# S5 output matmuls: new PSUM placement by state half across two banks, with GELU's read and the GLU weight row order adapted

A Trainium2 kernel in raw Bass, reviewed for correctness before it was run.

## The reference

~~~python
import math
import jax, jax.numpy as jnp
from jax import lax
import numpy as np
D_MODEL = 1024
BATCH = 1
SEQ = 512
DEPTH = 2
N_A_LAYERS = DEPTH // 2
N_B_LAYERS = DEPTH - N_A_LAYERS
S5_GROUP = 16
S5_GROUPS = D_MODEL // S5_GROUP
S5_STATE = 64
DT_MIN = 1e-3
DT_MAX = 1e-1
LAMBDA_RE_MAX = -1e-4
HEAD_DIM = 64
N_Q_HEADS = D_MODEL // HEAD_DIM
N_KV_HEADS = 4
Q_PER_KV = N_Q_HEADS // N_KV_HEADS
WINDOW = 128
BLOCK = 128
D_FF = 4 * D_MODEL
NORM_EPS = 1e-5
kernel_name = "yoco_s5_swa_sink_hybrid"
def rmsnorm(x, g):
    x32 = x.astype(jnp.float32)
    y = x32 * lax.rsqrt(jnp.mean(x32 * x32, axis=-1, keepdims=True) + NORM_EPS)
    return (y * g.astype(jnp.float32)).astype(x.dtype)
def s5_mixer(u, a_re, a_im, log_dt, b_re, b_im, c_re, c_im, d_skip, w_glu, b_glu):
    bsz, seq, _ = u.shape
    f32 = jnp.float32
    u32 = u.astype(f32)
    ug = u32.reshape(bsz, seq, S5_GROUPS, S5_GROUP)
    lam = lax.complex(jnp.minimum(a_re.astype(f32), LAMBDA_RE_MAX), a_im.astype(f32))
    dt = jnp.exp(log_dt.astype(f32))[:, None]
    lam_bar = jnp.exp(lam * dt)
    b_c = lax.complex(b_re.astype(f32), b_im.astype(f32))
    b_bar = ((lam_bar - 1.0) / lam)[:, :, None] * b_c
    bu = lax.complex(jnp.einsum('blgc,gpc->blgp', ug, jnp.real(b_bar)),
                     jnp.einsum('blgc,gpc->blgp', ug, jnp.imag(b_bar)))
    a = jnp.broadcast_to(lam_bar[None, None], (1, seq, S5_GROUPS, S5_STATE))
    def combine(left, right):
        a_l, b_l = left
        a_r, b_r = right
        return a_r * a_l, a_r * b_l + b_r
    _, states = lax.associative_scan(combine, (a, bu), axis=1)
    y = (jnp.einsum('blgp,gcp->blgc', jnp.real(states), c_re.astype(f32))
         - jnp.einsum('blgp,gcp->blgc', jnp.imag(states), c_im.astype(f32)))
    y = y.reshape(bsz, seq, D_MODEL) + d_skip.astype(f32) * u32
    y = jax.nn.gelu(y).astype(u.dtype)
    z = y @ w_glu + b_glu
    val, gate = jnp.split(z, 2, axis=-1)
    return val * jax.nn.sigmoid(gate)
def shared_kv(h, g_kv, w_kv, b_kv):
    bsz, seq, _ = h.shape
    kv = rmsnorm(h, g_kv) @ w_kv + b_kv
    k, v = jnp.split(kv, 2, axis=-1)
    return (k.reshape(bsz, seq, N_KV_HEADS, HEAD_DIM),
            v.reshape(bsz, seq, N_KV_HEADS, HEAD_DIM))
def window_blocks(t, nb):
    bsz = t.shape[0]
    tb = t.reshape(bsz, nb, BLOCK, N_KV_HEADS, HEAD_DIM)
    prev = jnp.concatenate([jnp.zeros_like(tb[:, :1]), tb[:, :-1]], axis=1)
    return jnp.moveaxis(jnp.concatenate([prev, tb], axis=2), 1, 0)
def swa_sink_attention(hn, k, v, w_q, b_q, sinks, w_o, b_o):
    bsz, seq, _ = hn.shape
    nb = seq // BLOCK
    f32 = jnp.float32
    scale = 1.0 / math.sqrt(HEAD_DIM)
    q = (hn @ w_q + b_q).reshape(bsz, nb, BLOCK, N_KV_HEADS, Q_PER_KV, HEAD_DIM)
    q = jnp.moveaxis(q, 1, 0)
    kw = window_blocks(k, nb)
    vw = window_blocks(v, nb)
    qi = jnp.arange(BLOCK)[:, None]
    kj = jnp.arange(2 * BLOCK)[None, :]
    diff = qi + BLOCK - kj
    band = (diff >= 0) & (diff < WINDOW)
    sink = sinks.astype(f32).reshape(N_KV_HEADS, Q_PER_KV)[None, :, :, None]
    def block_fn(args):
        n, qb, kb, vb = args
        s = jnp.einsum('bqkgd,bskd->bkgqs', qb.astype(f32), kb.astype(f32)) * scale
        valid = band & ((n - 1) * BLOCK + kj >= 0)
        s = jnp.where(valid, s, -jnp.inf)
        m = jnp.maximum(jnp.max(s, axis=-1), sink)
        p = jnp.exp(s - m[..., None])
        denom = jnp.sum(p, axis=-1) + jnp.exp(sink - m)
        o = jnp.einsum('bkgqs,bskd->bqkgd', p / denom[..., None], vb.astype(f32))
        return o.astype(hn.dtype)
    o = lax.map(block_fn, (jnp.arange(nb), q, kw, vw))
    o = jnp.moveaxis(o, 0, 1).reshape(bsz, seq, N_Q_HEADS * HEAD_DIM)
    return o @ w_o + b_o
def sq_relu_mlp(h, w_in, w_out):
    return jnp.square(jax.nn.relu(h @ w_in)) @ w_out
def setup_inputs(seed: int = 0) -> dict:
    key = jax.random.key(seed)
    ks = jax.random.split(key, 26)
    f32 = jnp.float32
    nrm = lambda k, shape, s: jax.random.normal(k, shape, f32) * s
    G, P, GC, D = S5_GROUPS, S5_STATE, S5_GROUP, D_MODEL
    HQ = N_Q_HEADS * HEAD_DIM
    HKV = N_KV_HEADS * HEAD_DIM
    x = jax.random.normal(ks[0], (BATCH, SEQ, D), f32)
    norm_mix = 1.0 + nrm(ks[1], (DEPTH, D), 0.02)
    norm_mlp = 1.0 + nrm(ks[2], (DEPTH, D), 0.02)
    norm_kv = 1.0 + nrm(ks[3], (D,), 0.02)
    norm_final = 1.0 + nrm(ks[4], (D,), 0.02)
    s5_a_re = -0.5 + nrm(ks[5], (N_A_LAYERS, G, P), 0.01)
    s5_a_im = (jnp.pi * jnp.arange(P, dtype=f32))[None, None, :] + nrm(ks[6], (N_A_LAYERS, G, P), 0.01)
    s5_log_dt = jax.random.uniform(ks[7], (N_A_LAYERS, G), f32, math.log(DT_MIN), math.log(DT_MAX))
    s5_b_re = nrm(ks[8], (N_A_LAYERS, G, P, GC), (2.0 * GC) ** -0.5)
    s5_b_im = nrm(ks[9], (N_A_LAYERS, G, P, GC), (2.0 * GC) ** -0.5)
    s5_c_re = nrm(ks[10], (N_A_LAYERS, G, GC, P), P ** -0.5)
    s5_c_im = nrm(ks[11], (N_A_LAYERS, G, GC, P), P ** -0.5)
    s5_d = nrm(ks[12], (N_A_LAYERS, D), 1.0)
    s5_w_glu = nrm(ks[13], (N_A_LAYERS, D, 2 * D), D ** -0.5)
    s5_b_glu = nrm(ks[14], (N_A_LAYERS, 2 * D), 0.01)
    w_kv = nrm(ks[15], (D, 2 * HKV), D ** -0.5)
    b_kv = nrm(ks[16], (2 * HKV,), 0.01)
    w_q = nrm(ks[17], (N_B_LAYERS, D, HQ), D ** -0.5)
    b_q = nrm(ks[18], (N_B_LAYERS, HQ), 0.01)
    sinks = nrm(ks[19], (N_B_LAYERS, N_Q_HEADS), 0.5)
    w_o = nrm(ks[20], (N_B_LAYERS, HQ, D), HQ ** -0.5)
    b_o = nrm(ks[21], (N_B_LAYERS, D), 0.01)
    w_mlp_in = nrm(ks[22], (DEPTH, D, D_FF), D ** -0.5)
    w_mlp_out = nrm(ks[23], (DEPTH, D_FF, D), D_FF ** -0.5)
    return {"x": x, "norm_mix": norm_mix, "norm_mlp": norm_mlp, "norm_kv": norm_kv,
            "norm_final": norm_final, "s5_a_re": s5_a_re, "s5_a_im": s5_a_im,
            "s5_log_dt": s5_log_dt, "s5_b_re": s5_b_re, "s5_b_im": s5_b_im,
            "s5_c_re": s5_c_re, "s5_c_im": s5_c_im, "s5_d": s5_d, "s5_w_glu": s5_w_glu,
            "s5_b_glu": s5_b_glu, "w_kv": w_kv, "b_kv": b_kv, "w_q": w_q, "b_q": b_q,
            "sinks": sinks, "w_o": w_o, "b_o": b_o, "w_mlp_in": w_mlp_in,
            "w_mlp_out": w_mlp_out}
def reference(x, norm_mix, norm_mlp, norm_kv, norm_final, s5_a_re, s5_a_im, s5_log_dt,
              s5_b_re, s5_b_im, s5_c_re, s5_c_im, s5_d, s5_w_glu, s5_b_glu, w_kv, b_kv,
              w_q, b_q, sinks, w_o, b_o, w_mlp_in, w_mlp_out):
    h = x
    k = v = None
    for layer in range(DEPTH):
        if layer < N_A_LAYERS:
            hn = rmsnorm(h, norm_mix[layer])
            h = h + s5_mixer(hn, s5_a_re[layer], s5_a_im[layer], s5_log_dt[layer],
                             s5_b_re[layer], s5_b_im[layer], s5_c_re[layer], s5_c_im[layer],
                             s5_d[layer], s5_w_glu[layer], s5_b_glu[layer])
        else:
            if layer == N_A_LAYERS:
                k, v = shared_kv(h, norm_kv, w_kv, b_kv)
            bi = layer - N_A_LAYERS
            hn = rmsnorm(h, norm_mix[layer])
            h = h + swa_sink_attention(hn, k, v, w_q[bi], b_q[bi], sinks[bi], w_o[bi], b_o[bi])
        h = h + sq_relu_mlp(rmsnorm(h, norm_mlp[layer]), w_mlp_in[layer], w_mlp_out[layer])
    return rmsnorm(h, norm_final)
_drawn_inputs = setup_inputs
def setup_inputs(seed=0):
    import zlib
    import numpy as np
    out = dict(_drawn_inputs(seed))
    spreads = {}
    factors = {'norm_mix': 6.371,
     'norm_kv': 8.0,
     'norm_final': 8.074,
     's5_a_re': 64.0,
     's5_b_glu': 8.0,
     'b_kv': 46.775,
     'b_q': 8.0,
     'sinks': 64.0,
     'b_o': 46.278}
    for name, (base, spread) in spreads.items():
        noise = np.random.default_rng([zlib.crc32(name.encode()), seed]).standard_normal(out[name].shape)
        drawn = base * np.exp(spread * noise) if base else spread * noise
        out[name] = __import__('jax').numpy.asarray(drawn.astype(out[name].dtype))
    for name, factor in factors.items():
        out[name] = (out[name] * factor).astype(out[name].dtype)
    return out
~~~

## The kernel before

This version failed with a data race:

~~~text
PsumBankConflict: PSUM bank conflict (core 0): PE WRITE(ps) and the earlier PE WRITE(ps) both use PSUM bank 3, partitions 64-95, and nothing orders them: the earlier instruction is PE instruction #86 and engine PE is only synchronized with PE instructions through #50. PSUM collision: two Tensor Engine matmuls from different row tiles (stationary operands at SBUF partitions 64 and 0, tiling mode 64x64) write the same PSUM bank quadrant (partitions 64-127 and 64-127) without ordering. The PE array runs different row tiles of one tiling mode concurrently; on trn2 this is NRT error 1004 (PSUM_COLLISION) at 4 or more fp32 columns per matmul and silently wrong sums at 1-2 columns. Order the two with a semaphore wait, or put them on different banks. (neuron-cc's scheduler fences such pairs, in a pass concourse does not run; Tile serializes the accesses to each PSUM bank.)
Prior Instruction I-3182 :  PE Matmult out=[dt.float32@ps_set+263680:[[4096, 64], [1, 128]]] in=[dt.float32@w_0_set+73744:[[1152, 64], [1, 128]], dt.float32@st_set+66560:[[1040, 64], [1, 64]]] start_tensor_calc=False stop_tensor_calc=False tile_size=(64, 64) tile_position=(64, 64) 
Current Instruction I-3183 :  PE Matmult out=[dt.float32@ps_set+263808:[[4096, 64], [1, 128]]] in=[dt.float32@w_0_set+160:[[1152, 64], [1, 128]], dt.float32@st_set+65:[[1040, 64], [1, 64]]] start_tensor_calc=False stop_tensor_calc=False tile_size=(64, 64) tile_position=(0, 64) 
~~~

Parts that the change does not touch are left out, as marked.

~~~python
from contextlib import ExitStack
import numpy as np
import concourse.bass as bass
from concourse import mybir
F32 = mybir.dt.float32
F32R = mybir.dt.float32r
ALU = mybir.AluOpType
ACT = mybir.ActivationFunctionType
AX = mybir.AxisListType
P = 128
D = 1024
L = 512
KT = D // P
FF = 4 * D
NB_FF = FF // D
EPS = 1e-5
J = 8
NK = L // J
C = 16
G = D // C
S = 64
GP = G // 2
OCT = 8
NO = G // OCT
OGP = OCT // 2
HD = 64
NQ = 16
NKV = 4
BLK = 128
NBLK = L // BLK
QUADS = 4
LAM_MAX = -1e-4
U_GLU = 0
U_MLP = (U_GLU + 2 * KT, U_GLU + 2 * KT + 2 * NB_FF * KT + 4 + 2 * KT)
U_KV = U_MLP[0] + 2 * NB_FF * KT
U_Q = U_KV + 4
U_O = U_Q + KT
NU = U_MLP[1] + 2 * NB_FF * KT
assert U_O + KT == U_MLP[1] and U_GLU == 0
PRM = {}
_at = 0
# ... lines 42 to 44 left out
N_PRM = _at
NPOW = J + 1
CST = {}
# ... lines 48 to 51 left out
N_CST = _at
LAM = {}
_at = 0
for _name, _n in (("a_re", GP), ("a_im", GP), ("log_dt", GP), ("pow", NPOW), ("chunk", NK)):
    LAM[_name] = (_at, _at + _n)
    _at += _n
N_LAM = _at
COL = {}
# ... lines 60 to 64 left out
N_COL = _at
H_MLP = (KT, KT + NB_FF * KT + KT)
H_O = KT + NB_FF * KT
SETUP_EXP, SETUP_PH, SETUP_L, SETUP_X, SETUP_MS = 4, 10, 23, 43, 47
SETUP_R8, SETUP_RSTD = 6, 10
T_DMA = 16 * J
H_FIRST = KT - 3
STAT_A = (1, 3, 4, 5)
TWO_PI = 6.283185
PI_ = 3.1415925
ROUND = 1.5 * 2.0 ** 23
def build(nc, panels, xu_d, x_d, lam_d, prm_d, dd_d, cst_d, mask_d, col_d, out_d):
    ctx = ExitStack()
    with ctx:
        def sb(name, shape, dt=F32, where=ctx):
            return where.enter_context(nc.sbuf_tensor(name, shape, dt))
        def sem(name):
            return ctx.enter_context(nc.semaphore(name))
        ps = ctx.enter_context(nc.psum_tensor("ps", [P, 8, 512], F32))
        cst = sb("cst", [P, N_CST])
        sb("to_line_h", [P, 96])
        before = ExitStack()
        sb("h_first", [P, H_FIRST, L], where=before)
        w_2 = sb("w_2", [P, 2, OGP, J + 1, C], where=before)
        before.close()
        h = sb("h", [P, KT, L])
        raw = sb("raw", [P, 2, D])
        early = ExitStack()
        sb("slots_hi", [P, 2, D], where=early)
        w_mul = sb("w_mul", [P, 3, OGP, J + 1, C], where=early)
        sb("slots_lo", [P, 4 * D - 3 * OGP * (J + 1) * C], where=early)
        k_im = sb("k_im", [P, 2, OGP, J, C], where=early)
        k_both = sb("k_both", [P, OGP, J, C], where=early)
        rs = sb("rs", [P, 2, OGP, NK], where=early)
        early.close()
        w_hi = sb("w_hi", [P, 4, D], F32R)
        w_lo = sb("w_lo", [P, 4, D], F32R)
        col = sb("col", [P, N_COL])
        acc = sb("acc", [P, L])
        rstd = sb("rstd", [P, L])
        rcol = sb("rcol", [P, NBLK])
        scol = sb("scol", [P, NBLK])
        t1 = sb("t1", [P, L])
        t2 = sb("t2", [P, 2, L])
        gate_sb = sb("gate_sb", [P, 2])
        eps = sb("eps", [P, 1])
        minus = sb("minus", [P, P], F32R)
        sq_sum = ps[:, 4, :]
        stat = ps[:, 7, :]
        phases = t1.rearrange("p (g k) -> p g k", k=NK)
        ph_round = rstd.rearrange("p (g k) -> p g k", k=NK)
        setup = ExitStack()
        small = sb("small", [P, 16, GP], where=setup)
        mag_arg = sb("mag_arg", [P, GP, NPOW], where=setup)
        ph_turn = sb("ph_turn", [P, GP, NPOW], where=setup)
        sin_l = sb("sin_l", [P, GP, NPOW], where=setup)
        cos_l = sb("cos_l", [P, GP, NPOW], where=setup)
        x_tmp = sb("x_tmp", [P, GP, J], where=setup)
        x_im = sb("x_im", [P, GP, J], where=setup)
        squares = sb("squares", [P, 2, OCT * NK], where=setup)
        setup.close()
        s5 = ExitStack()
        sb("hid0_hi", [P, KT - 2, L], where=s5)
        k_even = sb("k_even", [C, 4, 2, P], where=s5)
        sb("hid0_lo", [P, KT - 2, L], where=s5)
        k_odd = sb("k_odd", [C, 4, 2, P], where=s5)
        lam = sb("lam", [P, N_LAM], where=s5)
        xy = sb("xy", [P, G, NK], where=s5)
        prm = sb("prm", [P, N_PRM], where=s5)
        c_sum = sb("c_sum", [P, GP * C], where=s5)
        cosk = sb("cosk", [P, GP, NK], where=s5)
        sink_ = sb("sink_", [P, GP, NK], where=s5)
        decay = sb("decay", [P, GP, NK], where=s5)
        l_re = sb("l_re", [P, GP, NPOW], where=s5)
        l_sum = sb("l_sum", [P, GP, NPOW], where=s5)
        l_dif = sb("l_dif", [P, GP, NPOW], where=s5)
        x_dif = sb("x_dif", [P, GP, J], where=s5)
        rstd_u = sb("rstd_u", [P, 2, NK], where=s5)
        r8 = sb("r8", [P, GP], where=s5)
        turn8 = sb("turn8", [P, GP], where=s5)
        turn8_int = sb("turn8_int", [P, GP], where=s5)
        p_ri = sb("p_ri", [P, 2, 2, OGP, J, C], where=s5)
        w_0 = sb("w_0", [P, 2, OGP, J + 1, C], where=s5)
        w_1 = sb("w_1", [P, 2, OGP, J + 1, C], where=s5)
        v_ri = sb("v_ri", [P, 2, 2, OGP, P], where=s5)
        p_0 = sb("p_0", [P, 2, OGP, 2, 32], where=s5)
        toep = sb("toep", [P, 2, 4, 2, P], where=s5)
        st = sb("st", [P, 2, 2, OGP, NK + 1], where=s5)
        y_k = sb("y_k", [P, J, OGP * C], where=s5)
        dd = sb("dd", [P, 2, NO, 2, C], where=s5)
        s5.close()
# ... lines 156 to 205 left out
        def wait(eng, s, value):
            if not (isinstance(value, int) and value <= 0):
                eng.wait_ge(s, value)
        def C_(name):
            a, b = CST[name]
            return cst[:, a:b]
        def LM(name):
            a, b = LAM[name]
            return lam[:, a:b]
        def COLS(name):
            a, b = COL[name]
            return col[:, a:b]
        def PR(name):
            a, b = PRM[name]
            return prm[:, a:b]
        def octet(t, o):
            return t[:, o * OGP * C:(o + 1) * OGP * C].rearrange("p (g c) -> p g c", c=C)
        def pairs_of(o):
            return slice(o * OGP, (o + 1) * OGP)
        t_ps = ps[:, 1, :].rearrange("p (n g) -> p n g", g=GP)
        ph_ps, mag_ps, lim_ps, sq_ps = (ps[:, b, 0:GP * NPOW].rearrange("p (g n) -> p g n", n=NPOW) for b in (0, 5, 7, 2))
# ... lines 227 to 230 left out
        def window(n):
            return slice(BLK if n == 0 else 0, 2 * BLK)
        def halves_of(n):
            return (1,) if n == 0 else (0, 1)
        block = ctx.enter_context(nc.Block())
        @block.sync
        def _(sp):
# ... lines 238 to 241 left out
            for c in range(4):
                part = slice(2 * c * OCT, (2 * c + 2) * OCT)
                sp.dma_start(xy[:, part, :], xu_d[:, part, :]).then_inc(s_xu[c], 16)
            sp.dma_start(col[:], col_d).then_inc(s_col, 16)
            for s in range(2):
# ... lines 247 to 274 left out
            for c in range(2):
                cols = slice(c * L // 2, (c + 1) * L // 2)
                for m in range(0, KT, 2):
                    wait(sp, out_t, KT * c + m + 2)
# ... lines 279 to 281 left out
        def _(pool):
# ... lines 283 to 301 left out
            def inputs(o):
                part = xy[:, o * OCT:(o + 1) * OCT, :]
                tt(part, part, rstd_u[:, 0].unsqueeze(1).to_broadcast([P, OCT, NK]), mul).then_inc(u_done, 1)
            nc.gpsimd.memset(p_0[:], 0.0).then_inc(zeroed, 1)
            nc.gpsimd.memset(st[:], 0.0).then_inc(zeroed, 1)
            nc.gpsimd.memset(toep[:], 0.0).then_inc(zeroed, 1)
            nc.gpsimd.memset(decay[:, :, 0:1], 0.0).then_inc(zeroed, 1)
            wait(pool, s_prm, 16)
# ... lines 310 to 358 left out
        def _(a):
# ... lines 360 to 374 left out
            a.wait_ge(setup_a, SETUP_R8)
            act_fn(decay[:, :, 1:], r8[:].unsqueeze(2).to_broadcast([P, GP, NK - 1]), ACT.Copy).then_inc(decayed, 1)
            for o in range(NO):
                wait(a, s_xu[o // 2], 16)
                wait(a, sq_used, o - 1)
                act_fn(squares[:, o % 2, :], xy[:, o * OCT:(o + 1) * OCT, :].rearrange("p g k -> p (g k)"),
                       ACT.Square).then_inc(sq_ready, 1)
            wait(a, setup_v, SETUP_MS)
            act_fn(rstd_u[:, 0], rstd_u[:, 1], ACT.Sqrt).then_inc(setup_a, 1)
            def frame(c):
                wait(a, frame_v, 3 * c + 3)
                pairs = slice(8 * c, 8 * c + 8)
                act_fn(sink_[:, pairs], phases, ACT.Sin, scale=TWO_PI).then_inc(frame_a, 1)
                act_fn(cosk[:, pairs], phases, ACT.Sin, scale=PI_).then_inc(frame_a, 1)
                a.wait_ge(frame_a, 4 * c + 2)
                act_fn(cosk[:, pairs], cosk[:, pairs], ACT.Square).then_inc(frame_a, 1)
                a.wait_ge(frame_a, 4 * c + 3)
                act_fn(cosk[:, pairs], cosk[:, pairs], ACT.Copy, scale=-2.0, bias=1.0).then_inc(frame_a, 1)
            def copy_p(o):
                wait(a, p_done, 2 * o + 2)
                wait(a, zeroed, 3)
                wait(a, k_mm, o)
                for e in range(2):
                    r = slice(64 * e, 64 * e + 64)
                    act_fn(p_0[r, :, :, e, 0:C], p_ri[r, o % 2, :, :, 0, :], ACT.Copy).then_inc(p_copied, 1)
            def evacuate_v(o):
                wait(a, t_mm, o + 1)
                wait(a, b_mm, o - 1)
                act_fn(v_ri[:, o % 2].rearrange("p r g n -> p r (g n)"), ps[:, 0:2, :], ACT.Copy).then_inc(v_evac, 1)
            def evacuate_k(o):
                wait(a, k_mm, o + 1)
                wait(a, t_in[o % 2], T_DMA * (o // 2))
                for x in range(4):
                    act_fn(k_out[o % 2][:, x].rearrange("c g n -> c (g n)"), ps[32 * x:32 * x + C, 2, 0:2 * P],
                           ACT.Copy).then_inc(k_evac, 1)
            def gelu(o):
                wait(a, y_mm, o + 1)
                wait(a, y_turned, o)
                act_fn(y_k.rearrange("p j (g c) -> p g j c", c=C), ps[:, 3, :].rearrange("p (g j c) -> p g j c", j=J, c=C),
                       ACT.Gelu_apprx_tanh).then_inc(gelu_done, 1)
            def y_to_hi(o):
                wait(a, y_turned, o + 1)
                act_fn(hid[:, 0, 0, o, :], ps[:, 7, :], ACT.Copy).then_inc(y_hi, 1)
            def y_to_lo(o):
                wait(a, y_rest, o + 1)
                if o == NO - 2:
                    wait(a, t_in[1], T_DMA * NO // 2)
                act_fn(hid[:, 0, 1, o, :], ps[:, 7, :], ACT.Copy).then_inc(y_lo, 1)
            copy_p(0)
            evacuate_v(0)
            frame(0)
            evacuate_k(0)
            for o in range(NO):
                if o + 1 < NO:
                    copy_p(o + 1)
                if o > 0:
                    gelu(o - 1)
                if o + 1 < NO:
                    evacuate_v(o + 1)
                if o > 1:
                    y_to_lo(o - 2)
                if o + 1 < NO:
                    evacuate_k(o + 1)
                if o > 0:
                    y_to_hi(o - 1)
                if o + 1 < 4:
                    frame(o + 1)
            gelu(NO - 1)
            y_to_lo(NO - 2)
            y_to_hi(NO - 1)
            y_to_lo(NO - 1)
            def norm_hi(norm, m, outs):
                for g, dst in outs:
                    act_fn(dst[:, 0, m, :], h[:, m, :], ACT.Copy, scale=col[:, COL[g][0] + m:COL[g][0] + m + 1]
                           ).then_inc(n_hi, 1)
# ... lines 450 to 465 left out
            def mlp(layer):
# ... lines 467 to 479 left out
                if layer:
                    for c in range(2):
                        for m in range(KT // 2, KT):
                            half_square(U0, c, m)
                            if c == 1 and m == KT // 2:
                                deviation(0)
                    deviation(1)
            def half_square(U0, c, m):
                cols = slice(c * L // 2, (c + 1) * L // 2)
                a.wait_ge(bank_free, 4 + U0 + KT // 2 * c + m + 1)
                a.wait_ge(sq_acc, 3 * (KT - 1) + (3 * c if m > KT // 2 + 1 else 0) + m - 2)
                act_fn(t2[:, m % 2, cols], h[:, m, cols], ACT.Square).then_inc(sq_tmp, 1)
            def deviation(c):
                cols = slice(c * L // 2, (c + 1) * L // 2)
                a.wait_ge(stat_mm, 4 + c)
                act_fn(rstd[:, cols], ps[:, 7, cols], ACT.Sqrt, scale=1.0 / D, bias=eps[:, 0:1]).then_inc(stat_a, 1)
# ... lines 496 to 499 left out
            def exps(Q):
                u, n, q = Q // NBLK, Q % NBLK, Q % 2
                a.wait_ge(m_step, 3 * Q + 3)
                at = slice(window(n).start, 2 * BLK + 1)
                for j in range(4):
                    act_fn(s_sb[:, q, j, at], s_sb[:, q, j, at], ACT.Exp, bias=negm[:, q, j:j + 1],
                           accum_out=den[:, q, j:j + 1]).then_inc(p_exp, 1)
            def norm_p(Q):
# ... lines 508 to 529 left out
        def _(v):
# ... lines 531 to 537 left out
            def in_sb(i):
                return small[:, i]
            def in_ps(i):
                return t_ps[:, i]
            def over_pow(t):
                return t.unsqueeze(2).to_broadcast([P, GP, NPOW])
            def over_j(t):
                return t.unsqueeze(2).to_broadcast([P, GP, J])
            nc.vector.memset(eps[:], EPS).then_inc(bank_free, 4)
            wait(v, s_lam, 16)
# ... lines 548 to 554 left out
            assert count[0] == SETUP_EXP
            link(ts(in_ps(2), in_ps(2), 1.0 / (2.0 * np.pi), None, mul))
            link(ts(in_sb(5), in_ps(2), ROUND, ROUND, add, sub))
            link(tt(in_ps(2), in_ps(2), in_sb(5), sub))
# ... lines 559 to 630 left out
            def frame(c):
# ... lines 632 to 634 left out
                tt(turned, turn8[:, pairs].unsqueeze(2).to_broadcast([P, 8, NK]),
                   LM("chunk").unsqueeze(1).to_broadcast([P, 8, NK]), mul).then_inc(frame_v, 1)
                v.wait_ge(frame_v, 3 * c + 1)
                ts(ph_round, turned, ROUND, ROUND, add, sub).then_inc(frame_v, 1)
# ... lines 639 to 641 left out
            def run_states(o):
# ... lines 643 to 668 left out
                def pairs(t):
                    return t.rearrange("p (g k) -> p g k", k=NK)
                tt(st[:, q, 0, :, 1:], pairs(b[:, 0]), rs[:, 1], sub).then_inc(st_done, 1)
                tt(st[:, q, 1, :, 1:], pairs(b[:, 1]), rs[:, 0], add).then_inc(st_done, 1)
            wait(v, setup_p, 4)
            project_mul(0)
# ... lines 675 to 690 left out
            def normed(norm, n_base, m, outs):
# ... lines 692 to 695 left out
                if m > 0:
                    v.wait_ge(sq_tmp, norm * KT + m + 1)
                    wait(v, sq_acc, norm * (KT - 1) + m - 1)
                    tt(acc[:] if m == KT - 1 else sq_sum, sq_sum, t2[:, m % 2, :], ALU.add).then_inc(sq_acc, 1)
            def inverse(n, cols=False):
                wait(v, stat_mm, n + 1)
                if cols:
# ... lines 703 to 723 left out
            def mlp(layer):
# ... lines 725 to 727 left out
                def hidden(b, par):
                    for m in range(KT):
                        U = base + m + (0 if isinstance(b, int) and b == 0 else 2 * KT * b - KT)
# ... lines 731 to 768 left out
                def half_output(c, m):
# ... lines 770 to 773 left out
                    if m < KT - 1:
                        at = 3 * (KT - 1) + 3 * c + m
                        v.wait_ge(sq_tmp, 3 * KT + KT // 2 * c + m + 1)
                        v.wait_ge(sq_acc, at - 1)
                        tt((acc if m == KT - 2 else sq_sum)[:, cols], sq_sum[:, cols], t2[:, m % 2, cols], ALU.add
                           ).then_inc(sq_acc, 1)
                def scaled(c, tiles):
                    cols = slice(c * L // 2, (c + 1) * L // 2)
                    if tiles[0] == 0:
                        wait(v, stat_a, STAT_A[3] + c)
# ... lines 784 to 801 left out
            mlp(0)
            inverse(1, cols=True)
            wait(v, stat_a, STAT_A[1])
            for t in range(2):
# ... lines 806 to 856 left out
            def next_queries(Q):
                if Q % 2 == 0 and 2 + Q // 2 < KT:
                    queries(2 + Q // 2)
            skewed([(turned, 2), (denominators, 1), (maxima, 0), (o_low, 3), (next_queries, 0)])
# ... lines 861 to 869 left out
        def _(pe):
            mm, turn = nc.tensor.matmul, nc.tensor.transpose
            wait(pe, s_cst, 16)
            for o in range(NO):
                wait(pe, sq_ready, o + 1)
                mm(ps[:, 6, :], C_("same_step"), squares[:, o % 2, :], start=(o == 0), stop=(o == NO - 1)
                   ).then_inc(sq_used, 1)
            def fold(o):
                wait(pe, p_done, 2 * o + 2)
                wait(pe, v_evac, o)
                for ri in range(2):
                    for g in range(OGP):
                        last = turn(ps[:, ri, g * P:(g + 1) * P], p_ri[:, o % 2, ri, g].rearrange("p j c -> p (j c)"),
                                    ident)
                last.then_inc(t_mm, 1)
            def sums(o):
                q = o % 2
                wait(pe, v_evac, o + 1)
                wait(pe, u_done, o + 1)
                wait(pe, st_done, 2 * o - 2)
                for g in range(OGP):
                    for ri in range(2):
                        for e in range(2):
                            last = mm(ps[64 * e:64 * e + 64, 4 + 2 * q, (ri * OGP + g) * NK:(ri * OGP + g + 1) * NK],
                                      v_ri[:, q, ri, g, 64 * e:64 * e + 64], xy[:, o * OCT + 2 * g + e, :],
                                      start=True, stop=True)
                last.then_inc(b_mm, 1)
            def lags(o):
                wait(pe, w_done, 2 * o + 2)
                wait(pe, p_copied, 2 * o + 2)
                wait(pe, k_evac, 4 * o)
                if o == 0:
                    wait(pe, setup_p, 5)
                halves = (slice(0, 64), slice(64, P))
                for g2 in range(2):
                    for ri in range(2):
                        for half, r in enumerate(halves):
                            mm(ps[r, 2, g2 * P:(g2 + 1) * P], p_0[:, ri, 2 * half + g2].rearrange("p e c -> p (e c)"),
                               w_ri[o % 3][:, ri, 2 * half + g2, 0:J, :].rearrange("p j c -> p (j c)"),
                               start=(g2 == 0 and ri == 0), stop=False, skip_group_check=True)
                for r in halves:
                    last = mm(ps[r, 2, 0:2 * P].rearrange("p (g n) -> p g n", g=2)[:, :, 0:C], ident[:, r], dd[:, 0, o],
                              start=False, stop=True, skip_group_check=True)
                last.then_inc(k_mm, 1)
            def out_half(g, e):
                return slice(64 * (e ^ g % 2), 64 * (e ^ g % 2) + 64)
            def outputs(o):
                q = o % 2
                wait(pe, gelu_done, o)
                wait(pe, t_in[q], T_DMA * (o // 2 + 1))
                for g in range(OGP):
                    for e in range(2):
                        mm(ps[out_half(g, e), 3, g * P:(g + 1) * P], xy[:, o * OCT + 2 * g + e, :],
                           toep[:, q, 2 * (g // 2) + e, g % 2, :], start=(g == 0), stop=False, skip_group_check=True)
                wait(pe, st_done, 2 * o + 2)
                for g2 in range(0, OGP, 2):
                    for ri in range(2):
                        for g in (g2, g2 + 1):
                            for e in range(2):
                                r = slice(64 * e, 64 * e + 64)
                                last = mm(ps[out_half(g, e), 3, g * P:(g + 1) * P], st[r, q, ri, g, 0:NK],
                                          w_ri[o % 3][r, ri, g, 1:J + 1, :].rearrange("p j c -> p (j c)"), start=False,
                                          stop=(g == OGP - 1 and ri == 1), skip_group_check=True)
                last.then_inc(y_mm, 1)
            def turn_y(o):
                wait(pe, gelu_done, o + 1)
                wait(pe, y_lo, o)
                for j in range(J):
                    for r in (slice(0, 64), slice(64, P)):
                        last = mm(ps[r, 7, j * NK:(j + 1) * NK], y_k[:, j, :], ident[:, r], start=(j == 0), stop=False,
                                  skip_group_check=True)
                last.then_inc(y_turned, 1)
            def rest_y(o):
                wait(pe, negated, 1)
                wait(pe, y_hi, o + 1)
                mm(ps[:, 7, :], minus[:], hid[:, 0, 0, o, :], start=False, stop=True,
                   skip_group_check=True).then_inc(y_rest, 1)
            def paired(U, s, x, ready, tiles=range(KT), shift=0):
                if tiles[0] == 0:
                    pe.wait_ge(w_split, U + 2)
                    pe.wait_ge(bank_free, U + 2)
                for k in tiles:
                    wait(pe, ready[0], ready[1] + k)
                    w = slice(k * P, (k + 1) * P)
                    for b in (s, s + 1):
                        to = ps[:, (b + shift) % 4, :]
                        mm(to, w_hi[:, b, w], x[:, 0, k, :], start=(k == 0), stop=False)
                        mm(to, w_hi[:, b, w], x[:, 1, k, :], start=False, stop=False)
                        last = mm(to, w_lo[:, b, w], x[:, 0, k, :], start=False, stop=(k == KT - 1))
                        if k == KT - 1:
                            last.then_inc(unit_done, 1)
            fold(0)
            sums(0)
            lags(0)
            for o in range(NO):
                if o > 1:
                    rest_y(o - 2)
                if o + 1 < NO:
                    fold(o + 1)
# ... lines 969 to 981 left out
            def unit(U, s, x, ready=None, tiles=range(KT), bank=None, free=None):
# ... lines 983 to 986 left out
                for k in tiles:
                    if ready is not None:
                        wait(pe, ready[0], ready[1] + ready[2] * k)
                    w = slice(k * P, (k + 1) * P)
                    mm(ps[:, bank, :], w_hi[:, s, w], x[:, 0, k, :], start=(k == 0), stop=False)
                    mm(ps[:, bank, :], w_hi[:, s, w], x[:, 1, k, :], start=False, stop=False)
                    last = mm(ps[:, bank, :], w_lo[:, s, w], x[:, 0, k, :], start=False, stop=(k == KT - 1))
                if tiles[-1] == KT - 1:
                    last.then_inc(unit_done, 1)
            def units(n, U0, x, shift=0):
                with pe.Fori(0, n // 4) as i:
                    for s in range(4):
                        unit(U0 + 4 * i + s, s, x, bank=(s + shift) % 4)
            def stats(norm):
                wait(pe, sq_acc, (norm + 1) * (KT - 1))
                mm(ps[:, 7, :], ones, acc[:], start=True, stop=True).then_inc(stat_mm, 1)
            def column_stats():
                for n in range(NBLK):
                    last = mm(ps[:, 6, n:n + 1], acc[:, n * P:(n + 1) * P], ones[:, 0:1], start=True, stop=True)
                last.then_inc(stat_col_mm, 1)
            def mlp(layer):
                base = U_MLP[layer]
# ... lines 1009 to 1028 left out
            def final(U0, x, shift):
                pe.wait_ge(hid_lo, 2 * NB_FF * KT)
                units(KT // 2, U0, x, shift)
                for c in range(2):
                    cols = slice(c * L // 2, (c + 1) * L // 2)
                    for s in range(4):
                        U = U0 + 4 + s
# ... lines 1036 to 1038 left out
                        for k in range(KT):
                            w = slice(k * P, (k + 1) * P)
                            mm(to, w_hi[:, s, w], x[:, 0, k, cols], start=(k == 0), stop=False)
                            mm(to, w_hi[:, s, w], x[:, 1, k, cols], start=False, stop=False)
                            last = mm(to, w_lo[:, s, w], x[:, 0, k, cols], start=False, stop=(k == KT - 1))
                        last.then_inc(unit_done, 1)
                        if c == 1 and s == 0:
                            half_stats(0)
                half_stats(1)
            def half_stats(c):
                cols = slice(c * L // 2, (c + 1) * L // 2)
                wait(pe, sq_acc, 3 * (KT - 1) + 3 * c + KT - 2)
                wait(pe, stat_a, STAT_A[3] - 1 + c)
                mm(ps[:, 7, cols], ones, acc[:, cols], start=True, stop=False)
                wait(pe, sq_tmp, 4 * KT + KT // 2 * c)
                mm(ps[:, 7, cols], ones, t2[:, (KT - 1) % 2, cols], start=False, stop=True).then_inc(stat_mm, 1)
            paired(U_GLU, 0, hid[:, 0], (y_lo, 1), range(6, KT - 1))
            rest_y(NO - 1)
# ... lines 1057 to 1067 left out
            for n in range(NBLK):
                tok = slice(n * P, (n + 1) * P)
                out = ps[:, 2 + n // 2, (n % 2) * 2 * P:(n % 2 + 1) * 2 * P].rearrange("p (a m) -> p a m", a=2)
                for k in range(KT):
                    w = slice(k * P, (k + 1) * P)
                    mm(out, act[:, 0, k, tok], w_hi[:, 2:4, w], start=(k == 0), stop=False)
                    mm(out, act[:, 0, k, tok], w_lo[:, 2:4, w], start=False, stop=False)
                    last = mm(out, act[:, 1, k, tok], w_hi[:, 2:4, w], start=False, stop=(k == KT - 1))
            last.then_inc(unit_done, 2)
            def query_unit(m, tiles):
                free = 4 + U_KV + m + 1 if m < 2 else 4 + U_KV + 4 if m < 4 else 4 + U_Q + m - 1
# ... lines 1079 to 1088 left out
            def scores(Q):
# ... lines 1090 to 1092 left out
                wait(pe, kv_done, 2 + NBLK)
                at = window(n)
                for t in range(2):
                    for e in range(2):
                        r = slice(64 * e, 64 * e + 64)
                        last = mm(ps[:, e, t * 2 * BLK + at.start:(t + 1) * 2 * BLK], qT[r, 2 * u + t, n * BLK:(n + 1) * BLK],
                                  kT[r, u // 2, (n - 1) * BLK + at.start:(n + 1) * BLK], start=True, stop=True)
                last.then_inc(s_mm, 1)
            def turn_p(Q):
                u, n, q = Q // NBLK, Q % NBLK, Q % 2
# ... lines 1103 to 1105 left out
                for j in range(4):
                    for b in halves_of(n):
                        at = (j % 2) * 2 * BLK + b * BLK
                        last = turn(ps[:, 4 + j // 2, at:at + BLK], s_sb[:, q, j, b * BLK:(b + 1) * BLK], ident)
                last.then_inc(pt_mm, 1)
            def mix(Q):
                u, n, q = Q // NBLK, Q % NBLK, Q % 2
# ... lines 1113 to 1116 left out
                for t in range(2):
                    for b in halves:
                        for e in range(2):
                            kvh = 2 * (u // 2) + e
                            last = mm(ps[64 * e:64 * e + 64, 6 + q, t * BLK:(t + 1) * BLK],
                                      v_sb[:, n - 1 + b, kvh * HD:(kvh + 1) * HD], pT[:, q, 2 * e + t, b, :],
                                      start=(b == halves[0]), stop=(b == 1))
                last.then_inc(o_mm, 1)
            early, middle = range(0, 4), range(4, 6)
            beside = {Q: [(query_unit, 2 + (Q + 1) // 2, first_half if Q % 2 else second_half)]
# ... lines 1127 to 1140 left out
            for m in range(4, KT):
                unit(U_O + m, m % 4, hid[:, 1], bank=(m + 2) % 4)
            mlp(1)
def query_bank(m):
    return m if m < 2 else 2 + m % 2
def skewed(stages):
    last = QUADS * NBLK
    longest = max(lag for _, lag in stages if lag is not None)
    for Q in range(last + longest):
        for stage, lag in stages:
            if lag is None:
                stage(Q)
            elif 0 <= Q - lag < last:
                stage(Q - lag)
def _feature_rows(a):
    return a.T.reshape(KT, P, L).transpose(1, 0, 2)
def _panels(w):
    n = w.shape[1] // P
    return w.reshape(KT, P, n, P).transpose(2, 1, 0, 3).reshape(n, P, KT * P)
def kernel(**inputs):
    from concourse import bacc
    from concourse.bass_utils import run_bass_kernel_spmd
    f = {k: np.asarray(v) for k, v in inputs.items()}
    x = f["x"][0]
    def states(a):
        a = a.reshape((GP, 2, S) + a.shape[2:])
        return np.moveaxis(a, 0, 2).reshape((P, GP) + a.shape[3:])
    def cols(a):
        return a.reshape(-1, P).T
    def rows(a):
        return np.broadcast_to(a, (P, a.size))
    group = NQ // NKV
    by_row_half = [(2 * (u // 2) + e) * group + (2 * u + t) % group for u in range(QUADS) for e in range(2) for t in range(2)]
    heads = [(2 * (t // group) + e) * group + t % group for t in range(NQ // 2) for e in range(2)]
    panels = []
    octets = f["s5_w_glu"][0].reshape(NO, OGP, 2, C, 2 * D)
    glu = _panels(np.stack([octets[:, g, [g % 2, 1 - g % 2]] for g in range(OGP)], axis=2).reshape(D, 2 * D))
    for m in range(KT):
        panels += [glu[m], glu[KT + m]]
    def mlp(layer):
        w_in = _panels(f["w_mlp_in"][layer])
        w_out = [_panels(f["w_mlp_out"][layer][b * D:(b + 1) * D]) for b in range(NB_FF)]
        order = [w_in[0:KT]]
        for b in range(1, NB_FF):
            order += [w_in[b * KT:(b + 1) * KT], w_out[b - 1]]
        order.append(w_out[NB_FF - 1])
        return [p for block in order for p in block]
    panels += mlp(0)
    panels += list(_panels(f["w_kv"]))
    panels += list(_panels(f["w_q"][0].reshape(D, NQ, HD)[:, heads].reshape(D, D)))
    panels += list(_panels(f["w_o"][0].reshape(NQ, HD, D)[heads].reshape(D, D)))
    panels += mlp(1)
    def pair_rows(a):
        return np.broadcast_to(a.reshape(GP, 2, 1, C), (GP, 2, S, C)).transpose(1, 2, 0, 3).reshape(P, -1)
    lam = np.concatenate([
        states(f["s5_a_re"][0]), states(f["s5_a_im"][0]), states(np.broadcast_to(f["s5_log_dt"][0][:, None], (G, S))),
        rows(np.arange(NPOW)), rows(np.arange(NK))], axis=1).astype(np.float32)
    prm = np.concatenate([
        states(f["s5_c_re"][0].transpose(0, 2, 1)).reshape(P, -1),
        states(f["s5_c_im"][0].transpose(0, 2, 1)).reshape(P, -1),
        states(f["s5_b_re"][0]).reshape(P, -1), states(f["s5_b_im"][0]).reshape(P, -1),
        pair_rows(f["norm_mix"][0])], axis=1)
    def diagonals(a):
        d = np.zeros((2, 2, 32, NO, 2, C), np.float32)
        a = a.reshape(NO, 2, 2, 2, C)
        for c in range(C):
            d[:, :, c, :, :, c] = a[..., c].transpose(1, 3, 0, 2)
        return d.reshape(P, NO, 2, C)
    dd = np.stack([diagonals(f["s5_d"][0]), diagonals(f["norm_mix"][0])], axis=1)
    b_kv, b_glu = f["b_kv"], f["s5_b_glu"][0]
    col = np.concatenate([
        cols(b_glu[:D]), cols(b_glu[D:]), cols(f["norm_mlp"][0]), cols(f["norm_kv"]), cols(f["norm_mix"][1]),
        cols(f["norm_mlp"][1]), cols(f["norm_final"]), cols(b_kv[:NKV * HD]),
        cols(f["b_q"][0].reshape(NQ, HD)[heads].reshape(-1)), cols(f["b_o"][0]), rows(b_kv[NKV * HD:]),
        rows(f["sinks"][0][by_row_half])], axis=1)
    step = np.arange(P) // C
    cst = np.concatenate([
        step[:, None] == step[None, :], np.eye(P), np.ones((P, P))], axis=1).astype(np.float32)
    back = np.arange(BLK)[:, None] + BLK - np.arange(2 * BLK)[None, :]
    inside = (back >= 0) & (back < BLK)
    mask = np.where(inside, 0.0, -1e30).astype(np.float32)
    arrays = {
        "panels": np.stack(panels),
        "xu": x.reshape(NK, J, G, C)[:, ::-1].transpose(1, 3, 2, 0).reshape(P, G, NK),
        "x_rows": _feature_rows(x), "lam": lam, "prm": prm, "dd": dd, "cst": cst, "mask": mask, "col": col,
    }
    arrays = {k + "_in": np.ascontiguousarray(v) for k, v in arrays.items()}
    nc = bacc.Bacc("TRN2", target_bir_lowering=False, num_devices=1)
    aps = [nc.dram_tensor(k, v.shape, F32, kind="ExternalInput").ap() for k, v in arrays.items()]
    out = nc.dram_tensor("out", (KT, P, L), F32, kind="ExternalOutput").ap()
    build(nc, *aps, out)
    r = run_bass_kernel_spmd(nc, [arrays], core_ids=[0])
    return r.results[0]["out"].transpose(2, 0, 1).reshape(1, L, D)
~~~

## The change

The state matmuls of an octet run in two row tiles of the PE array, one for each member `e` of a group pair, and the two must not write one PSUM bank quadrant unordered. The change gives each row tile its own bank. `y_ps` is a 512-column window over the upper half of bank 2 and the lower half of bank 3, and `out_of(g, e)` sends `e = 0` to the first and `e = 1` to the second. GELU reads the same window, and the rows of the GLU weight are permuted on the host to match the new channel order.

~~~diff
--- before.py
+++ after.py
@@ -108,8 +108,9 @@
         t2 = sb("t2", [P, 2, L])
         gate_sb = sb("gate_sb", [P, 2])
         eps = sb("eps", [P, 1])
         minus = sb("minus", [P, P], F32R)
+        y_ps = ps.rearrange("p b n -> p (b n)")[:, 2 * L + 2 * P:3 * L + 2 * P]
         sq_sum = ps[:, 4, :]
         stat = ps[:, 7, :]
         phases = t1.rearrange("p (g k) -> p g k", k=NK)
         ph_round = rstd.rearrange("p (g k) -> p g k", k=NK)
@@ -409,9 +410,9 @@
                            ACT.Copy).then_inc(k_evac, 1)
             def gelu(o):
                 wait(a, y_mm, o + 1)
                 wait(a, y_turned, o)
-                act_fn(y_k.rearrange("p j (g c) -> p g j c", c=C), ps[:, 3, :].rearrange("p (g j c) -> p g j c", j=J, c=C),
+                act_fn(y_k.rearrange("p j (g c) -> p g j c", c=C), y_ps.rearrange("p (g j c) -> p g j c", j=J, c=C),
                        ACT.Gelu_apprx_tanh).then_inc(gelu_done, 1)
             def y_to_hi(o):
                 wait(a, y_turned, o + 1)
                 act_fn(hid[:, 0, 0, o, :], ps[:, 7, :], ACT.Copy).then_inc(y_hi, 1)
@@ -910,27 +911,28 @@
                 for r in halves:
                     last = mm(ps[r, 2, 0:2 * P].rearrange("p (g n) -> p g n", g=2)[:, :, 0:C], ident[:, r], dd[:, 0, o],
                               start=False, stop=True, skip_group_check=True)
                 last.then_inc(k_mm, 1)
-            def out_half(g, e):
-                return slice(64 * (e ^ g % 2), 64 * (e ^ g % 2) + 64)
+            def out_of(g, e):
+                half, at = 64 * (e ^ g % 2), (2 * e + g // 2) * P
+                return y_ps[half:half + 64, at:at + P]
             def outputs(o):
                 q = o % 2
                 wait(pe, gelu_done, o)
                 wait(pe, t_in[q], T_DMA * (o // 2 + 1))
                 for g in range(OGP):
                     for e in range(2):
-                        mm(ps[out_half(g, e), 3, g * P:(g + 1) * P], xy[:, o * OCT + 2 * g + e, :],
-                           toep[:, q, 2 * (g // 2) + e, g % 2, :], start=(g == 0), stop=False, skip_group_check=True)
+                        mm(out_of(g, e), xy[:, o * OCT + 2 * g + e, :],
+                           toep[:, q, 2 * (g // 2) + e, g % 2, :], start=(g < 2), stop=False, skip_group_check=True)
                 wait(pe, st_done, 2 * o + 2)
                 for g2 in range(0, OGP, 2):
                     for ri in range(2):
                         for g in (g2, g2 + 1):
                             for e in range(2):
                                 r = slice(64 * e, 64 * e + 64)
-                                last = mm(ps[out_half(g, e), 3, g * P:(g + 1) * P], st[r, q, ri, g, 0:NK],
+                                last = mm(out_of(g, e), st[r, q, ri, g, 0:NK],
                                           w_ri[o % 3][r, ri, g, 1:J + 1, :].rearrange("p j c -> p (j c)"), start=False,
-                                          stop=(g == OGP - 1 and ri == 1), skip_group_check=True)
+                                          stop=(ri == 1 and g2 == 2), skip_group_check=True)
                 last.then_inc(y_mm, 1)
             def turn_y(o):
                 wait(pe, gelu_done, o + 1)
                 wait(pe, y_lo, o)
@@ -1173,9 +1175,10 @@
     by_row_half = [(2 * (u // 2) + e) * group + (2 * u + t) % group for u in range(QUADS) for e in range(2) for t in range(2)]
     heads = [(2 * (t // group) + e) * group + t % group for t in range(NQ // 2) for e in range(2)]
     panels = []
     octets = f["s5_w_glu"][0].reshape(NO, OGP, 2, C, 2 * D)
-    glu = _panels(np.stack([octets[:, g, [g % 2, 1 - g % 2]] for g in range(OGP)], axis=2).reshape(D, 2 * D))
+    glu = np.stack([octets[:, (i ^ e)::2, e] for i in range(2) for e in range(2)], axis=1)
+    glu = _panels(glu.reshape(D, 2 * D))
     for m in range(KT):
         panels += [glu[m], glu[KT + m]]
     def mlp(layer):
         w_in = _panels(f["w_mlp_in"][layer])
~~~

## The check

The check is the build for the chip, then a run in the instruction-level simulator with its race detector on. The run must end, and the outputs must be finite and agree with the reference within bounds. The ways it can end:

A. it passes
B. a data race: two accesses to the same memory (SBUF, PSUM or DRAM) that nothing orders, a PSUM bank conflict among them
C. a semaphore race: a wait that different increments can meet, or an increment or clear that is not ordered with a wait and can change what the wait sees
D. deadlock or hang: instructions wait on each other for ever, whether the build finds the cycle, the simulator stops, or the run times out
E. NaN or inf turns up in an output or on the way
F. wrong values: finite, but they differ from the reference by more than the check allows
G. a read of memory that was never written or still holds another tile's data, or an access out of bounds
H. the build refuses the kernel: no space, an operand or instruction that the hardware rules do not allow, or a check of the builder such as low-precision accumulation
I. the chip stops the program with an error

## The review, before the run

**Geometry.** `y_ps` covers flat columns 1280 to 1791, which are bank 2 columns 256–511 and bank 3 columns 0–255. `out_of` uses `(2 * e + g // 2) * P`, so `e = 0` lies wholly in bank 2 and `e = 1` wholly in bank 3. No matmul crosses a bank. GELU reads two adjacent banks in one instruction, as `evacuate_v` already does.

**Reported conflict.** The stationary `st[r, ...]` starts at partition 0 for `e = 0` and 64 for `e = 1`. Bank 2 therefore sees only row tile 0 and bank 3 only row tile 64. That pair is cured.

**Accumulation bits.** `start=(g < 2)` gives one start to each bank and partition half:
- (g0,e0): bank 2, low half
- (g1,e0): bank 2, high half
- (g0,e1): bank 3, high half
- (g1,e1): bank 3, low half

For g = 2 and 3 the bits are clear, so the first write overwrites. `stop=(ri == 1 and g2 == 2)` is set on the last matmul of each of the four regions. `lags` also starts groups in bank 2, but PE order keeps the two groups whole, and a start clears bits, not data. Safe.

**Row order.** After `turn_y`, the row within an octet is `64*i + 16*(2e + g//2) + c` with `i = e ^ g%2`. The new stack puts (i, e) outermost, then `(i ^ e)::2`, then c. This matches.

**Sharing of bank 2 across engines.** Bank 2 already belongs to `lags`, which writes columns 0–255, and to `evacuate_k`, which reads them on ScalarE. There are now two new pairs to order.

1. `gelu(o)` reading bank 2 against `lags(o+2)` writing it. `sums(o+2)` waits `v_evac` ≥ o+3, and `evacuate_v(o+2)` follows `gelu(o)` on ScalarE. `lags(o+2)` comes after `sums(o+2)` on PE. Ordered.

2. `evacuate_k(o+1)` reading bank 2 against `outputs(o)` writing it. The PE loop is partly omitted, but the old failure message fixes its order.
   - Matmuls and transposes: 8 (`same_step`) + 8 (`fold(0)`) + 16 (`sums(0)`) + 10 (`lags(0)`) + 8 (`fold(1)`) = 50.
   - Adding `sums(1)` 16 and `lags(1)` 10 gives 76. The eight Toeplitz matmuls end at 84, and the second state matmul is #86, exactly the one named.
   - So `lags(1)` precedes `outputs(0)`.

After `lags(1)` increments `k_mm` to 2, ScalarE may run `evacuate_k(1)`, which reads `ps[32 * x:32 * x + C, 2, 0:2 * P]`. Meanwhile PE enters `outputs(0)`. Its waits are `gelu_done` ≥ 0, which is dropped, and `t_in[0]` ≥ 128, which concerns octet 0's Toeplitz DMAs and so only `evacuate_k(0)`. The later `st_done` wait concerns the Vector engine.

In the other direction, `evacuate_k(1)` waits for `k_mm` ≥ 2 and `t_in[1]` ≥ 0, and never for `y_mm`. `gelu(0)` comes after it on ScalarE.

The message gives independent evidence. At #86 PE was synchronized only through #50. Had PE waited on anything after `evacuate_k(1)`, which itself waits for the last matmul of `lags(1)`, that figure would be above 50. The change adds no wait.

The first Toeplitz matmul of `outputs(0)` writes bank 2, partitions 0–63. `evacuate_k(1)` with x = 0 reads bank 2, partitions 0–15. Their columns are disjoint, but the Trainium skill's PSUM page says a TensorE write and a ScalarE read collide per bank and 32-partition quadrant, whichever columns they use. With outputs confined to bank 3 this overlap was harmless. The pattern repeats for later octets. This place deserves the least trust.

**Other checks.** The last `gelu` precedes `y_to_lo(NO - 2)` on ScalarE, which helps cover reuse of banks 2 and 3 by the GLU units. Setup's use of bank 2 (`sq_ps`, `xa_ps`) lies before `lags(0)`, which waits `w_done` ≥ 2. Counts of `y_mm`, `gelu_done` and `k_mm` are unchanged. No new read of unwritten memory appears: all 512 columns of `y_ps` are written on both halves.

Chances: A 4%, B 91%, C 0.5%, D 0.5%, E 0.5%, F 1.5%, G 0.5%, H 1%, I 0.5%.

Forecast: B

## The result

The version failed with a data race.

~~~text
PsumBankConflict: PSUM bank conflict (core 0): PE WRITE(ps) and the earlier Activation READ(ps) both use PSUM bank 2, partitions 0-31, and nothing orders them: the earlier instruction is Activation instruction #34 and engine PE is only synchronized with Activation instructions through #33. Two engines may not access one 2048-byte PSUM bank within the same 32-partition quadrant at the same time, reads included and whether or not their bytes overlap (here partitions 0-15 on Activation and 0-63 on PE): the bank is one single-ported RAM per partition and the hardware does not arbitrate. On trn2 the NEFF runs to completion and NRT reports TRAINIUM_NC_ERROR_TYPE_PSUM_COLLISION (NRT_EXEC_COMPLETED_WITH_ERR, code 1004), a colliding read can return corrupted data and a colliding Activation or DVE write is mostly dropped; measured for every pairing of a PE write, an Activation read or write and a DVE read or write in one block, clean across quadrants and across banks. Order the two with a semaphore wait, or put them on different banks. (neuron-cc's scheduler fences such pairs, in a pass concourse does not run; Tile serializes the accesses to each PSUM bank.)
Prior Instruction I-456 : ACT Activation wait:S[k_mm]>=2 out=[dt.float32@k_odd_set:[[1024, 16], [1, 256]]] in=[dt.float32@ps_set+1024:[[4096, 16], [1, 256]], 0, 1, 0] func=ActivationFunctionType.Copy  update:S[k_evac]++1
Current Instruction I-3172 :  PE Matmult wait:S[toep_in0]>=128 out=[dt.float32@ps_set+1280:[[4096, 64], [1, 128]]] in=[dt.float32@toep_set:[[2048, 128], [1, 128]], dt.float32@xy_set:[[4096, 128], [1, 64]]] start_tensor_calc=True stop_tensor_calc=False tile_size=(128, 64) tile_position=(0, 0) 
~~~

## The repair

A later version passed the same check. Against the failing version:

~~~diff
--- before.py
+++ after.py
@@ -893,18 +893,19 @@
                         for e in range(2):
                             last = mm(ps[64 * e:64 * e + 64, 4 + 2 * q, (ri * OGP + g) * NK:(ri * OGP + g + 1) * NK],
                                       v_ri[:, q, ri, g, 64 * e:64 * e + 64], xy[:, o * OCT + 2 * g + e, :],
                                       start=True, stop=True)
                 last.then_inc(b_mm, 1)
             def lags(o):
                 wait(pe, w_done, 2 * o + 2)
                 wait(pe, p_copied, 2 * o + 2)
                 wait(pe, k_evac, 4 * o)
+                wait(pe, gelu_done, o - 1)
                 if o == 0:
                     wait(pe, setup_p, 5)
                 halves = (slice(0, 64), slice(64, P))
                 for g2 in range(2):
                     for ri in range(2):
                         for half, r in enumerate(halves):
                             mm(ps[r, 2, g2 * P:(g2 + 1) * P], p_0[:, ri, 2 * half + g2].rearrange("p e c -> p (e c)"),
                                w_ri[o % 3][:, ri, 2 * half + g2, 0:J, :].rearrange("p j c -> p (j c)"),
                                start=(g2 == 0 and ri == 0), stop=False, skip_group_check=True)
@@ -913,20 +914,22 @@
                               start=False, stop=True, skip_group_check=True)
                 last.then_inc(k_mm, 1)
             def out_of(g, e):
                 half, at = 64 * (e ^ g % 2), (2 * e + g // 2) * P
                 return y_ps[half:half + 64, at:at + P]
             def outputs(o):
                 q = o % 2
                 wait(pe, gelu_done, o)
                 wait(pe, t_in[q], T_DMA * (o // 2 + 1))
-                for g in range(OGP):
-                    for e in range(2):
+                for e in (1, 0):
+                    if e == 0 and o + 1 < NO:
+                        wait(pe, k_evac, 4 * o + 8)
+                    for g in range(OGP):
                         mm(out_of(g, e), xy[:, o * OCT + 2 * g + e, :],
                            toep[:, q, 2 * (g // 2) + e, g % 2, :], start=(g < 2), stop=False, skip_group_check=True)
                 wait(pe, st_done, 2 * o + 2)
                 for g2 in range(0, OGP, 2):
                     for ri in range(2):
                         for g in (g2, g2 + 1):
                             for e in range(2):
                                 r = slice(64 * e, 64 * e + 64)
                                 last = mm(out_of(g, e), st[r, q, ri, g, 0:NK],
~~~

## Which parts matter

Each of these was run through the same check:

- only the part of the repair at lines 902 to 902 (from `if o == 0:`) of the failing version: failed with a data race, as before
- only the part of the repair at lines 922 to 923 (from `for g in range(OGP):`) of the failing version: failed with a data race, as before

## Why

**Fault.** The change moves half of each octet's output matmuls into bank 2. `y_ps` starts at flat column `2 * L + 2 * P` = 1280, which is column 256 of bank 2. `out_of` sends every `e = 0` matmul there. Columns 0–255 of that bank already carry the `lags` matmuls, and ScalarE reads them in `evacuate_k` as `ps[32 * x:32 * x + C, 2, 0:2 * P]`. The columns are disjoint, but a PSUM conflict is judged per bank and 32-partition quadrant. The change adds no wait.

**The two instructions.**
- The Activation read waits `k_mm` ≥ 2, writes `k_odd` and reads `ps_set+1024`, which is bank 2 column 0, on 16 partitions. That is `evacuate_k(1)` with `x = 0`.
- The PE write waits `toep_in0` ≥ 128 = `T_DMA` × 1 with T_DMA = 16 × 8, and writes `ps_set+1280` on 64 partitions from partition 0. That is the first Toeplitz matmul of `outputs(0)`, g = 0 and e = 0.

**Why nothing orders them.** On ScalarE the first loop trip runs `copy_p(1)`, `evacuate_v(1)`, `evacuate_k(1)`. Activation instruction #34 is the first copy of `evacuate_k(1)`, so #33 is `evacuate_v(1)`. PE knows of #33 because `sums(1)` waits `v_evac` ≥ 2. Nothing on PE before `outputs(0)` waits for a later ScalarE instruction: in `lags(1)` the wait on `k_evac` is ≥ 4, which ends at `evacuate_k(0)`. In `outputs(0)`, `gelu_done` ≥ 0 is dropped, and the Toeplitz DMAs of octet 0 follow `evacuate_k(0)`. In the other direction, `evacuate_k(1)` never waits for `y_mm`.

**Repair, second part.** `wait(pe, k_evac, 4 * o + 8)` asks for the four copies of each of octets 0 to o+1, so `evacuate_k(o + 1)` has finished before the first bank 2 write of `outputs(o)`. The state matmuls come later still. This cures the reported pair: the increments belong to the ScalarE copies themselves. The new order `for e in (1, 0)` lets the four bank 3 matmuls run before that wait. Keeping the old order with the wait in front of the loop should order the pair as well (not run). The start and stop flags are untouched, and the first matmul into each bank half is the same one.

**Repair, first part.** `wait(pe, gelu_done, o - 1)` in `lags(o)` orders it after `gelu(o - 2)`, which now reads bank 2 as well. The other ScalarE waits printed in `lags(o)` do not reach that far (the lines that increment `w_done` are left out). `p_copied` ends at `copy_p(o)`, and `k_evac` ≥ 4o ends at `evacuate_k(o - 1)`. Both stand before `gelu(o - 2)` on ScalarE.

**What the part runs decide.** The first part alone fails with a data race. Its wait is dropped for `lags(0)` and `lags(1)`, so nothing before `outputs(0)` changes. The second part alone also fails with a data race, although its wait orders the reported pair. So a second race existed, and the `gelu_done` wait is needed to remove it. Both parts are therefore necessary, and together they pass.

**Not settled.** The message of the second race is not printed. `gelu(o - 2)` reading bank 2 against `lags(o)` writing it is the pair that the added wait fits; that it was the pair reported is an inference. It would require that `lags` comes ahead of `sums` in the PE loop, and of any other PE wait that reaches that `gelu`. The PE loop body is left out.

## On a chip

Yes, if the two accesses overlap in time: the Trainium skill's PSUM page measured a TensorE write and a ScalarE read of one bank and quadrant, disjoint columns included, as raising `PSUM_COLLISION` (status 1004), with the reader mostly getting wrong data. Here that reader is `evacuate_k`, so `k_odd`, the source for the Toeplitz blocks, could be corrupted. Whether the two would really coincide on a chip is not shown.

## The review in hindsight

The review forecast B and named the exact pair: `evacuate_k(1)` with x = 0 against the first Toeplitz matmul of `outputs(0)`. The deciding step was to list the waits of both sides and then to use the old message. Counting PE instructions to #86 placed `lags(1)` before `outputs(0)`, and "synchronized only through #50" ruled out a hidden wait for `evacuate_k(1)` in the omitted loop lines. The new message agrees, with PE synchronized through #33, which is `evacuate_v(1)`.

There is a real flaw. On `gelu(o)` against `lags(o+2)` it wrote "`lags(o+2)` comes after `sums(o+2)` on PE. Ordered." The printed code gives that order only for octet 0, in `fold(0)`, `sums(0)`, `lags(0)`. The count to #86 shows that both `sums(1)` and `lags(1)` precede `outputs(0)`, not which comes first.

The ScalarE waits printed inside `lags` do not cover that `gelu`: `p_copied` and `k_evac` both end at ScalarE instructions issued before it. The pair should have stayed open. The second part of the repair alone still raced, and the `gelu_done` wait added to `lags` fits this pair, though the message of that run is not shown.

## What to carry to other kernels

When matmul outputs move to another PSUM bank to escape one conflict, list every other user of the new bank, each engine's reads included, and find the wait that orders each pair in both directions. Disjoint columns do not help, because the Trainium skill's PSUM page counts collisions per bank and 32-partition quadrant. A reader that moves along with the data needs the same list: here a repair of the reported pair alone still raced, and it took a wait for `gelu` in `lags` as well. Do not call a pair ordered through an instruction sequence that the code has shown only for a prologue.
